# A change to a kernel

A Trainium2 kernel in Tile for eight cores. Each change is traced through the code before it is run; then its result is given, and at the end why.

## The inputs

From the reference program:

~~~python
D_MODEL = 1024
BATCH = 1
SEQ = 512
DEPTH = 1
N_META = 16
BLOCK = 128
PAD = BLOCK - N_META
CHUNK = 64
HG_HEADS = D_MODEL // 128
HG_DK = 128
HG_DV = 128
HG_KDIM = HG_HEADS * HG_DK
HG_WIDTH = HG_HEADS * HG_DV
DA_HEADS = D_MODEL // 128
DA_D = 64
DA_WIDTH = DA_HEADS * 2 * DA_D
ROPE_DIM = DA_D // 4
ROPE_THETA = 500000.0
EPS = 1e-6
PROJ_SIZES = (HG_KDIM, HG_KDIM, HG_WIDTH, HG_WIDTH,
              DA_WIDTH, DA_WIDTH, DA_WIDTH, DA_WIDTH, D_MODEL, D_MODEL)
PROJ_WIDTH = sum(PROJ_SIZES)
kernel_name = "hgrn2_diffattn_gated_hybrid"
_drawn_inputs = setup_float32
def setup_float32(seed: int = 0) -> dict:
    key = jax.random.key(0)
    ks = jax.random.split(key, 14)
    f32 = jnp.float32
    nrm = lambda k, shape, s: jax.random.normal(k, shape, f32) * s
    return {
        "x": nrm(ks[0], (BATCH, SEQ, D_MODEL), 1.0),
        "meta_tokens": nrm(ks[1], (N_META, D_MODEL), 1.0),
        "norm_g": 1.0 + nrm(ks[2], (DEPTH, D_MODEL), 0.02),
        "w_in": nrm(ks[3], (DEPTH, D_MODEL, PROJ_WIDTH), D_MODEL ** -0.5),
        "hg_lb_logits": nrm(ks[4], (DEPTH + 1, HG_KDIM), 0.5),
        "hg_norm_g": 1.0 + nrm(ks[5], (DEPTH, HG_DV), 0.02),
        "da_lambda": nrm(ks[6], (DEPTH, 4, DA_D), 0.1),
        "da_norm_g": 1.0 + nrm(ks[7], (DEPTH, 2 * DA_D), 0.02),
        "w_branch_a": nrm(ks[8], (DEPTH, HG_WIDTH, D_MODEL), HG_WIDTH ** -0.5),
        "w_branch_b": nrm(ks[9], (DEPTH, DA_WIDTH, D_MODEL), DA_WIDTH ** -0.5),
        "w_out": nrm(ks[10], (DEPTH, D_MODEL, D_MODEL), D_MODEL ** -0.5),
        "final_g": 1.0 + nrm(ks[11], (D_MODEL,), 0.02),
    }
def setup_float32(seed=0):
    import zlib
    import numpy as np
    out = dict(_drawn_inputs(seed))
    spreads = {}
    factors = {'norm_g': 3.44, 'hg_norm_g': 8.0, 'da_norm_g': 8.0, 'final_g': 2.827}
    for name, (base, spread) in spreads.items():
        noise = np.random.default_rng([zlib.crc32(name.encode()), seed]).standard_normal(out[name].shape)
        drawn = base * np.exp(spread * noise) if base else spread * noise
        out[name] = __import__('jax').numpy.asarray(drawn.astype(out[name].dtype))
    for name, factor in factors.items():
        out[name] = (out[name] * factor).astype(out[name].dtype)
    return out
def setup_inputs():
    return {k: jnp.asarray(v).astype(jnp.bfloat16) for k, v in setup_float32(0).items()}
~~~

## The kernel

This version passes the check below. Lines that stand in the diff are not repeated here, as marked.

~~~python
import math
import numpy as np
import ml_dtypes
import concourse.bass as bass
from concourse import mybir
F32 = mybir.dt.float32
BF = mybir.dt.bfloat16
ALU = mybir.AluOpType
ACT = mybir.ActivationFunctionType
AX = mybir.AxisListType
D = 1024
EPS = 1e-6
LAM_INIT = 0.8 - 0.6 * math.exp(-0.3 * 0)
GROUPS = [list(range(8))]
LV = 6
def input_shard_spec():
    return {}
def _constants():
    r = np.arange(128)
    neg = np.where(r[None, :] <= r[:, None], 0.0, -1e30).astype(np.float32)
    swap = np.zeros((128, 128), np.float32)
    half = 8
    inv = 500000.0 ** (-np.arange(half, dtype=np.float32) * 2.0 / 16)
    pos = np.arange(528, dtype=np.float32)
    ang = pos[:, None] * inv[None, :].astype(np.float32)
    cos, sin = np.cos(ang), np.sin(ang)
    c = np.ones((128, 528), np.float32)
    s = np.zeros((128, 528), np.float32)
    for b in (0, 64):
        for j in range(half):
            a, e = b + j, b + half + j
            c[a] = cos[:, j]
            c[e] = cos[:, j]
            s[a] = sin[:, j]
            s[e] = -sin[:, j]
            swap[e, a] = 1.0
            swap[a, e] = 1.0
    lm = np.zeros((128, LV, 32), np.float32)
    sp = (r % 32)[:, None]
    tt = np.arange(32)[None, :]
    lm[:, 0] = sp == tt
    for i, h in enumerate((1, 2, 4, 8, 16)):
        lm[:, i + 1] = (sp // (2 * h) == tt // (2 * h)) & ((sp // h) % 2 == 0) & ((tt // h) % 2 == 1)
    c1 = np.concatenate([neg, swap, lm.reshape(128, -1)], 1)
    c2 = np.concatenate([c, s], 1)
    return c1.astype(ml_dtypes.bfloat16), c2.astype(ml_dtypes.bfloat16)
def kernel(tc, ins, outs):
    nc = tc.nc
    x, meta, w_in = ins["x"], ins["meta_tokens"], ins["w_in"]
    out = outs[0]
    c1n, c2n = _constants()
    c1d = nc.inline_tensor(c1n, name="cst_a")
    c2d = nc.inline_tensor(c2n, name="cst_b")
    with (
        tc.sbuf_pool(name="sb", bufs=1) as sb,
        tc.sbuf_pool(name="rot", bufs=2) as rot,
        tc.psum_pool(name="pj", bufs=3) as pjp,
        tc.psum_pool(name="wk", bufs=5) as wkp,
    ):
        def pj():
            return pjp.tile([128, 512], F32, name="pj", tag="pj")
# ... lines 62 to 78 stand in the diff
        wt = {n: sb.tile([128, 8, 128], BF, name=f"w_{n}") for n in sec if n not in ("hi", "av")}
        wvv = sb.tile([128, 8, 256], BF, name="w_v")
        wt["hi"], wt["av"] = wvv[:, :, 0:128], wvv[:, :, 128:256]
# ... lines 82 to 97 stand in the diff
            load_w(n)
# ... lines 99 to 107 stand in the diff
        for t, n in ((wA, "w_branch_a"), (wB, "w_branch_b"), (wO, "w_out")):
            v = ins[n][0].rearrange("(k p) c -> p k c", p=128)
            for q in range(4):
                nc.sync.dma_start(out=t[:, 2 * q:2 * q + 2, :], in_=v[:, 2 * q:2 * q + 2, :])
        xr = sb.tile([64, D], BF, name="xr")
        nc.sync.dma_start(out=xr[:], in_=x[0, bass.ds(pid * 64, 64), :])
        fgr = sb.tile([128, 512], BF, name="fgr")
# ... lines 115 to 186 stand in the diff
        fa, fb, fnb = lbt[:, 1:2], lbt[:, 2:3], lbt[:, 3:4]
# ... lines 188 to 259 stand in the diff
            if h >= 16:
                nb = 512 // h
            off = F[h].shape[1] - nb
            Fh = F[h][:, off:].rearrange("p (b two) -> p b two", two=2)
            F[2 * h] = sb.tile([128, nb // 2], F32, name=f"F{2 * h}")
            (nc.vector if h == 1 else nc.gpsimd).tensor_mul(F[2 * h][:], Fh[:, :, 0], Fh[:, :, 1])
            ko = 0 if h < 16 else (16 if K[h].shape[1] == 528 else 0)
            kv = K[h][:, ko:].rearrange("p (b two h) -> p b two h", two=2, h=h)
# ... lines 268 to 275 stand in the diff
            Q[2 * h] = sb.tile([128, 512], BF, name=f"Q{2 * h}")
            qn = Q[2 * h][:].rearrange("p (b two h) -> p b two h", two=2, h=h)
            nc.vector.tensor_mul(qn[:, :, 1, :], qv[:, :, 1, :],
# ... lines 279 to 285 stand in the diff
            t = K[hh]
            return t[:, t.shape[1] - 512:]
        pa, pb = wk(), wk()
        lev = [(qd[:], ks(1)), (Q[1][:], ks(1)), (Q[2][:], ks(2)), (Q[4][:], ks(4)), (Q[8][:], ks(8)),
               (Q[16][:], ks(16))]
        for l, (qq, kk) in enumerate(lev):
            for c in range(4):
                for a in range(4):
                    j = 4 * c + a
                    dst = pa if l < 4 else pb
                    o = (l % 4) * 128 + c * 32
                    nc.tensor.matmul(dst[32 * a:32 * a + 32, o:o + 32], kk[:, 32 * j:32 * j + 32],
                                     qq[:, 32 * j:32 * j + 32], start=True, stop=True,
                                     tile_position=(0, 32 * a))
        for c in range(4):
            for a in (0, 2):
                j = 4 * c + a
                nc.tensor.matmul(pb[32 * a:32 * a + 32, 256 + c * 32:288 + c * 32], ks(32)[:, 32 * j:32 * j + 32],
                                 Q[32][:, 32 * j + 32:32 * j + 64], start=True, stop=True,
                                 tile_position=(0, 32 * a))
        ma = sb.tile([128, 4, 4, 32], BF, name="ma")
        mb = sb.tile([128, 2, 4, 32], BF, name="mb")
        for dst, src, l0, nl in ((ma, pa, 0, 4), (mb, pb, 4, 2)):
            nc.vector.tensor_mul(dst[:], src[:, 0:128 * nl].rearrange("p (l c t) -> p l c t", l=nl, c=4),
                                 lmask[:, l0:l0 + nl, :].unsqueeze(2).to_broadcast([128, nl, 4, 32]))
        nc.vector.tensor_add(ma[:, 0:2], ma[:, 0:2], ma[:, 2:4])
        nc.vector.tensor_add(ma[:, 0:2], ma[:, 0:2], mb[:])
        ATd = AT[:].rearrange("p s (t e) -> p (s t) e", e=32)
        for a in range(4):
            pr = slice(32 * a, 32 * a + 32)
            dview = ATd[pr, a::20, :]
            nc.vector.tensor_add(dview, ma[pr, 0], ma[pr, 1])
            if a in (0, 2):
                nc.scalar.copy(ATd[pr, a + 1::20, :], pb[pr, 256:384].rearrange("p (c t) -> p c t", c=4))
        p1, p2, p3 = wk(), wk(), wk()
        nc.tensor.matmul(p1[:, 0:128], ks(128)[:, 0:128], Q[128][:, 128:256], start=True, stop=True)
        nc.tensor.matmul(p1[:, 128:384], K[256][:, 0:128], Q[256][:, 256:512], start=True, stop=True)
        nc.tensor.matmul(p1[:, 384:512], ks(128)[:, 256:384], Q[128][:, 384:512], start=True, stop=True)
        nc.tensor.matmul(p2[:, 0:256], K[256][:, 128:256], Q[256][:, 256:512], start=True, stop=True)
# ... lines 325 to 332 stand in the diff
        for c in range(4):
            nc.vector.tensor_copy(AT[0:64, c, 128 * c + 64:128 * c + 128], p2[0:64, 256 + 64 * c:320 + 64 * c])
        ATm = sb.tile([128, 512], BF, name="ATm")
        nc.scalar.copy(ATm[:], p3[:])
        oA = wk()
        for i in range(4):
            o = oA[:, 128 * i:128 * i + 128]
# ... lines 340 to 384 stand in the diff
                else:
# ... lines 386 to 473 stand in the diff
                          in_=fin[64 * hh:64 * hh + 64, :, :])
~~~

## The check

Each version is built for the chip and then run in the instruction-level simulator with its race detector on. The run must end, and the outputs must be finite and agree with the reference within bounds. A version can fail by a data race, a semaphore race, a deadlock, NaN or inf, wrong values, a read of memory that it has not written, or a refusal by the build. The simulator fills memory that was never written with NaN and refuses most reads of bytes that still belong to an earlier tile. Tile gives a tile its slot at its first write; tiles of one tag take their slots in the order in which the code first writes them, while other ready work may be reordered; a deadlock over slots is found when the kernel is built. The race detector takes semaphore waits and drains, with what follows from them, as order. Queue order serves between TensorE's matmuls and transposes, except in the row-tile case below; on another engine it does not order a compute instruction's write after an earlier compute instruction's read, whatever the distance. It also counts as data races, when nothing orders them, two engines on one PSUM bank and 32-partition quadrant, reads included; two matmuls from different row tiles of one tiling mode into one bank and quadrant; and two Pool instructions in which different Q7 cores both read or both write the same 16 partitions, the cores being counted from each operand's start partition. A wait on an engine's compute instruction covers its earlier compute instructions. Most reads of SBUF or PSUM bytes last written under another tensor's name are refused, padding included.

## Change 1, to the kernel above

~~~diff
--- before.py
+++ after.py
@@ -62,17 +62,19 @@
         def wk(shape=(128, 512), dt=F32):
             return wkp.tile(list(shape), dt, name="wk", tag="wk")
         xs = [sb.tile([128, D], BF, name=f"x{j}") for j in range(4)]
-        mt = sb.tile([16, D], BF, name="mt")
+        mt = sb.tile([128, D], BF, name="mt")
+        nc.vector.memset(mt[:], 0.0)
         for j in range(4):
             nc.sync.dma_start(out=xs[j][:], in_=x[0, 128 * j:128 * (j + 1), :])
-        sm = sb.tile([12, 128], BF, name="sm")
-        nc.scalar.dma_start(out=sm[0:8, :], in_=ins["norm_g"][0, :].rearrange("(k p) -> k p", p=128))
-        nc.scalar.dma_start(out=mt[:], in_=meta[:, :])
+        sm = sb.tile([8, 128], BF, name="sm")
+        nc.scalar.dma_start(out=sm[:], in_=ins["norm_g"][0, :].rearrange("(k p) -> k p", p=128))
         ident = sb.tile([128, 128], BF, name="ident")
         nc.gpsimd.memset(ident[:], 0.0)
         nc.gpsimd.affine_select(out=ident[:], in_=ident[:], compare_op=ALU.not_equal, fill=1.0, base=0,
                                 pattern=[[-1, 128]], channel_multiplier=1)
         ident = ident[:]
+        mhalf = sb.tile([128, 8], F32, name="mhalf")
+        nc.gpsimd.memset(mhalf[:], -0.5)
         pid = nc.sync.partition_id()
         wv = w_in[0].rearrange("(k p) c -> p k c", p=128)
         sec = dict(hq=0, hf=1, hi=2, hz=3, aq=4, ak=5, av=6, az=7, ga=8, gb=9)
@@ -82,16 +84,22 @@
         def load_w(n):
             nc.sync.dma_start(out=wt[n][:, :, :], in_=wv[:, :, bass.ds(pid * 128 + sec[n] * 1024, 128)])
         load_w("hf")
-        nc.sync.dma_start(out=sm[8:10, :], in_=ins["hg_lb_logits"][:, bass.ds(pid * 128, 128)])
-        nc.gpsimd.dma_start(out=sm[10:11, :], in_=ins["hg_norm_g"][:, :])
-        nc.gpsimd.dma_start(out=sm[11:12, :], in_=ins["da_norm_g"][:, :])
+        for a in range(4):
+            nc.gpsimd.dma_start(out=mt[32 * a + 16:32 * a + 32, :], in_=meta[:, :])
+        sm2 = sb.tile([4, 128], BF, name="sm2")
+        nc.sync.dma_start(out=sm2[0:2, :], in_=ins["hg_lb_logits"][:, bass.ds(pid * 128, 128)])
+        nc.gpsimd.dma_start(out=sm2[2:3, :], in_=ins["hg_norm_g"][:, :])
+        nc.gpsimd.dma_start(out=sm2[3:4, :], in_=ins["da_norm_g"][:, :])
+        lamr = sb.tile([128, 256], BF, name="lamr")
+        nc.gpsimd.dma_start(
+            out=lamr[:], in_=ins["da_lambda"][0].rearrange("a b -> (a b)").unsqueeze(0).to_broadcast([128, 256]))
         load_w("hq")
         load_w("ak")
-        load_w("aq")
         c1 = sb.tile([128, 256 + LV * 32], BF, name="c1")
         c2 = sb.tile([128, 1056], BF, name="c2")
+        nc.sync.dma_start(out=c2[:], in_=c2d[:, :])
         nc.sync.dma_start(out=c1[:], in_=c1d[:, :])
-        nc.sync.dma_start(out=c2[:], in_=c2d[:, :])
+        load_w("aq")
         load_w("hi")
         load_w("av")
         for n in ("hz", "ga", "gb", "az"):
@@ -99,9 +107,6 @@
         neg, swap = c1[:, 0:128], c1[:, 128:256]
         lmask = c1[:, 256:].rearrange("p (l t) -> p l t", l=LV)
         cosT, sinT = c2[:, 0:528], c2[:, 528:1056]
-        lamr = sb.tile([128, 256], BF, name="lamr")
-        nc.gpsimd.dma_start(
-            out=lamr[:], in_=ins["da_lambda"][0].rearrange("a b -> (a b)").unsqueeze(0).to_broadcast([128, 256]))
         wA = sb.tile([128, 8, D], BF, name="wA")
         wB = sb.tile([128, 8, D], BF, name="wB")
         wO = sb.tile([128, 8, D], BF, name="wO")
@@ -115,72 +120,76 @@
         for hf_ in range(2):
             nc.sync.dma_start(out=fgr[64 * hf_:64 * hf_ + 64, :],
                               in_=ins["final_g"][512 * hf_:512 * hf_ + 512].unsqueeze(0).to_broadcast([64, 512]))
-        mhalf = sb.tile([128, 8], F32, name="mhalf")
-        nc.gpsimd.memset(mhalf[:], -0.5)
         warm = sb.tile([128, 1], F32, name="warm")
         nc.scalar.activation(warm[:], mhalf[:, 0:1], ACT.Exp)
-        warm2 = sb.tile([128, 1], F32, name="warm2")
-        one1 = sb.tile([128, 1], F32, name="one1")
-        nc.gpsimd.memset(one1[:], 1.0)
-        nc.gpsimd.tensor_tensor(out=warm2[:], in0=one1[:], in1=mhalf[:, 0:1], op=ALU.pow)
         wz = sb.tile([128, 512], BF, name="wz")
         nc.vector.memset(wz[:], 0.0)
+        ones = sb.tile([128, 128], F32, name="ones")
+        nc.vector.memset(ones[:], 1.0)
         pwm = wk()
-        for _ in range(14):
+        for _ in range(5):
             nc.tensor.matmul(pwm[:], wz[:, 0:128], wz[:], start=True, stop=True)
+        uT = sb.tile([128, 8, 512], BF, name="uT")
+        uTm = sb.tile([128, 8, 32], BF, name="uTm")
+        cols = sb.tile([128, 12], F32, name="cols")
         ss = sb.tile([128, 10], F32, name="ss")
         rs = sb.tile([128, 5], F32, name="rs")
-        xh = [sb.tile([128, D], BF, name=f"xh{j}") for j in range(4)]
-        mh = sb.tile([16, D], BF, name="mh")
-        uT = sb.tile([128, 8, 640], BF, name="uT")
-        pst = wk([128, 128], BF)
-        cols = sb.tile([128, 12], F32, name="cols")
-        nc.tensor.transpose(pst[:, 0:8], sm[0:8, :], ident[0:8, 0:8])
-        nc.vector.tensor_copy(cols[:, 0:8], pst[:, 0:8])
+        dgr = sb.tile([128, 5, 128], F32, name="dgr")
+        pst = wk([128, 8], BF)
+        nc.tensor.transpose(pst[:], sm[:], ident[0:8, 0:8])
+        nc.vector.tensor_copy(cols[:, 0:8], pst[:])
         NA = 512
-        tiles = [(xs[0], xh[0], 128, 0), (mt, mh, 16, 4)] + [(xs[j], xh[j], 128, j) for j in (1, 2, 3)]
-        for src, dst, n, j in tiles:
-            s0, s1 = ss[0:n, 2 * j:2 * j + 1], ss[0:n, 2 * j + 1:2 * j + 2]
-            r_ = rs[0:n, j:j + 1]
-            nc.scalar.activation(dst[0:n, 0:NA], src[0:n, 0:NA], ACT.Square, scale=1.0 / 32, accum_out=s0)
-            nc.vector.tensor_tensor_reduce(dst[0:n, NA:], src[0:n, NA:], src[0:n, NA:], 1.0 / D, EPS, ALU.mult,
-                                           ALU.add, s1)
-            nc.vector.tensor_add(s0, s0, s1)
-            nc.gpsimd.tensor_tensor(out=r_, in0=s0, in1=mhalf[0:n, 0:1], op=ALU.pow)
-            nc.vector.tensor_scalar(dst[0:n, :], src[0:n, :], r_, None, ALU.mult)
-            if n == 128:
-                pt = wk([128, 8, 128], BF)
-                for k in range(8):
-                    nc.tensor.transpose(pt[:, k, :], dst[:, 128 * k:128 * k + 128], ident)
-                c0 = 128 + 128 * j
-                nc.vector.tensor_mul(uT[:, 0:5, c0:c0 + 128], pt[:, 0:5, :],
-                                     cols[:, 0:5].unsqueeze(2).to_broadcast([128, 5, 128]))
-                for k in range(5, 8):
-                    nc.scalar.activation(uT[:, k, c0:c0 + 128], pt[:, k, :], ACT.Copy, scale=cols[:, k:k + 1])
-            else:
-                pt = wk([128, 8, 16], BF)
-                for k in range(8):
-                    nc.tensor.transpose(pt[:, k, :], dst[0:16, 128 * k:128 * k + 128], ident[0:16, 0:16])
-                nc.vector.tensor_mul(uT[:, :, 112:128], pt[:],
-                                     cols[:, 0:8].unsqueeze(2).to_broadcast([128, 8, 16]))
-        nc.gpsimd.memset(uT[:, :, 0:112], 0.0)
-        AT = sb.tile([128, 4, 512], BF, name="AT")
-        for c in range(4):
-            nc.gpsimd.memset(AT[:, c, 128 * c:128 * c + 128], 0.0)
-        Km = sb.tile([128, 128], BF, name="Km")
-        nc.gpsimd.memset(Km[:, 0:112], 0.0)
-        P = [[sb.tile([128, 128 + 128 * (i + 1)], BF, name=f"P{i}{h}") for h in range(2)] for i in range(4)]
-        for i in range(4):
-            for h in range(2):
-                nc.gpsimd.memset(P[i][h][:, 0:112], 0.0)
-        pair = sb.tile([128, 128], F32, name="pair")
-        for a in range(2):
-            for b in range(2):
-                nc.gpsimd.tensor_copy(pair[64 * a:64 * a + 64, 64 * b:64 * b + 64],
-                                      ident[64 * a:64 * a + 64, 64 * a:64 * a + 64])
-        pst2 = wk([128, 128], BF)
-        nc.tensor.transpose(pst2[:, 0:12], sm[0:12, :], ident[0:12, 0:12])
-        nc.vector.tensor_copy(cols[:, 8:12], pst2[:, 8:12])
+        NV = 5
+        def tpose(j):
+            pt = wk([128, 8, 128], BF)
+            for k in range(8):
+                nc.tensor.transpose(pt[:, k, :], xs[j][:, 128 * k:128 * k + 128], ident)
+            c = slice(128 * j, 128 * j + 128)
+            nc.vector.tensor_mul(uT[:, 0:NV, c], pt[:, 0:NV, :],
+                                 cols[:, 0:NV].unsqueeze(2).to_broadcast([128, NV, 128]))
+            for k in range(NV, 8):
+                nc.scalar.activation(uT[:, k, c], pt[:, k, :], ACT.Copy, scale=cols[:, k:k + 1])
+        def stats(src, j):
+            junk = rot.tile([128, 512], BF, name="jk1", tag="jk1")
+            junk2 = rot.tile([128, 512], BF, name="jk2", tag="jk2")
+            s0, s1 = ss[:, 2 * j:2 * j + 1], ss[:, 2 * j + 1:2 * j + 2]
+            nc.scalar.activation(junk[:], src[:, 0:NA], ACT.Square, scale=1.0 / 32, accum_out=s0)
+            nc.vector.tensor_tensor_reduce(junk2[:], src[:, NA:], src[:, NA:], 1.0 / D, EPS, ALU.mult, ALU.add, s1)
+        def rstd(j):
+            s0, s1 = ss[:, 2 * j:2 * j + 1], ss[:, 2 * j + 1:2 * j + 2]
+            nc.gpsimd.tensor_add(s0, s0, s1)
+            nc.gpsimd.tensor_tensor(out=rs[:, j:j + 1], in0=s0, in1=mhalf[:, 0:1], op=ALU.pow)
+            nc.vector.tensor_scalar(dgr[:, j, :], ident, rs[:, j:j + 1], None, ALU.mult)
+        for j in range(4):
+            tpose(j)
+        pt = wk([128, 8, 32], BF)
+        for k in range(8):
+            nc.tensor.transpose(pt[:, k, :], mt[0:32, 128 * k:128 * k + 128], ident[0:32, 0:32])
+        nc.vector.tensor_mul(uTm[:], pt[:], cols[:, 0:8].unsqueeze(2).to_broadcast([128, 8, 32]))
+        for j in range(4):
+            stats(xs[j], j)
+            rstd(j)
+        stats(mt, 4)
+        rstd(4)
+        def proj(n, with_meta=False):
+            ps = pj()
+            pm = wk([128, 16]) if with_meta else None
+            for k in range(8):
+                nc.tensor.matmul(ps[:], wt[n][:, k, :], uT[:, k, :], start=k == 0, stop=k == 7)
+                if with_meta:
+                    nc.tensor.matmul(pm[:], wt[n][:, k, :], uTm[:, k, 16:32], start=k == 0, stop=k == 7)
+            return ps, pm
+        rb = sb.tile([128, 528], F32, name="rb")
+        prb, prm = wk(), wk([128, 32])
+        for j in range(4):
+            nc.tensor.matmul(prb[:, 128 * j:128 * j + 128], ones[:], dgr[:, j, :], start=True, stop=True)
+        nc.tensor.matmul(prm[:], ones[0:32, :], dgr[0:32, 4, 0:32], start=True, stop=True)
+        nc.scalar.copy(rb[:, 16:528], prb[:])
+        nc.scalar.copy(rb[:, 0:16], prm[:, 16:32])
+        rbs = rb[:, 16:528]
+        pst2 = wk([128, 4], BF)
+        nc.tensor.transpose(pst2[:], sm2[:], ident[0:4, 0:4])
+        nc.vector.tensor_copy(cols[:, 8:12], pst2[:])
         lbt = sb.tile([128, 4], F32, name="lbt")
         nc.vector.tensor_sub(lbt[:, 0:1], cols[:, 8:9], cols[:, 9:10])
         nc.scalar.activation(lbt[:, 0:1], lbt[:, 0:1], ACT.Tanh, scale=0.5)
@@ -188,72 +197,71 @@
         nc.vector.tensor_scalar(fa, lbt[:, 0:1], 0.25, 0.75, ALU.mult, ALU.add)
         nc.vector.tensor_scalar(fb, lbt[:, 0:1], -0.25, 0.25, ALU.mult, ALU.add)
         nc.vector.tensor_scalar(fnb, lbt[:, 0:1], 0.25, -0.25, ALU.mult, ALU.add)
-        gcol = sb.tile([128, 2], F32, name="gcol")
-        nc.vector.tensor_scalar(gcol[:, 0:1], cols[:, 10:11], 0.5, None, ALU.mult)
-        nc.vector.tensor_scalar(gcol[:, 1:2], cols[:, 11:12], 0.5 * (1.0 - LAM_INIT), None, ALU.mult)
-        lamp = sb.tile([128, 2, 64], F32, name="lamp")
-        lams = sb.tile([128, 4], F32, name="lams")
-        nlam = lams[:, 3:4]
-        def lam_calc():
-            lr = lamr[:].rearrange("p (a b c) -> p a b c", a=2, b=2)
-            nc.vector.tensor_mul(lamp[:], lr[:, :, 0, :], lr[:, :, 1, :])
-            nc.vector.tensor_reduce(lams[:, 0:2], lamp[:], axis=AX.X, op=ALU.add)
-            nc.scalar.activation(lams[:, 0:2], lams[:, 0:2], ACT.Exp)
-            nc.vector.tensor_sub(lams[:, 2:3], lams[:, 1:2], lams[:, 0:1])
-            nc.vector.tensor_scalar(lams[:, 3:4], lams[:, 2:3], -LAM_INIT, None, ALU.add)
-        def proj(n, with_meta=False):
-            ps = pj()
-            pm = wk([128, 16]) if with_meta else None
-            for k in range(8):
-                nc.tensor.matmul(ps[:], wt[n][:, k, :], uT[:, k, 128:640], start=k == 0, stop=k == 7)
-                if with_meta:
-                    nc.tensor.matmul(pm[:], wt[n][:, k, :], uT[:, k, 112:128], start=k == 0, stop=k == 7)
-            return ps, pm
         ps, pm = proj("hf", True)
         th = sb.tile([128, 528], F32, name="th")
-        nc.scalar.activation(th[:, 0:16], pm[:], ACT.Tanh, scale=0.5)
-        nc.scalar.activation(th[:, 16:528], ps[:], ACT.Tanh, scale=0.5)
+        nc.vector.tensor_mul(th[:, 0:16], pm[:], rb[:, 0:16])
+        nc.vector.tensor_mul(th[:, 16:528], ps[:], rbs)
+        nc.scalar.activation(th[:], th[:], ACT.Tanh, scale=0.5)
         F = {1: sb.tile([128, 528], F32, name="F1")}
         K = {1: sb.tile([128, 528], BF, name="K1")}
         nc.vector.tensor_scalar(F[1][:], th[:], fb, fa, ALU.mult, ALU.add)
-        nc.vector.tensor_scalar(K[1][:], th[:], fnb, fb, ALU.mult, ALU.add)
+        nc.scalar.activation(K[1][:], th[:], ACT.Identity, scale=fnb, bias=fb)
         ps, _ = proj("hq")
         qd = sb.tile([128, 512], BF, name="qd")
-        nc.scalar.copy(qd[:], ps[:])
+        nc.vector.tensor_mul(qd[:], ps[:], rbs)
         Q = {1: sb.tile([128, 512], BF, name="Q1")}
-        nc.vector.tensor_mul(Q[1][:], ps[:], F[1][:, 16:528])
+        nc.vector.tensor_mul(Q[1][:], qd[:], F[1][:, 16:528])
+        cosr = sb.tile([128, 528], F32, name="cosr")
+        sinr = sb.tile([128, 528], F32, name="sinr")
+        nc.gpsimd.tensor_mul(cosr[:], rb[:], cosT)
+        nc.gpsimd.tensor_mul(sinr[:], rb[:], sinT)
         qk = {}
         for n, scl in (("ak", 1.0), ("aq", 0.125)):
             ps, pm = proj(n, n == "ak")
             w = 528 if n == "ak" else 512
-            o = 528 - w
-            r0 = sb.tile([128, w], BF, name=f"raw_{n}")
-            nc.scalar.mul(r0[:, w - 512:w], ps[:], scl)
+            m0 = w - 512
+            a = sb.tile([128, w], BF, name=f"ra_{n}")
+            b = sb.tile([128, w], BF, name=f"rb_{n}")
+            nc.vector.tensor_mul(b[:, m0:], ps[:], sinr[:, 16:528])
+            nc.vector.tensor_mul(a[:, m0:], ps[:], cosr[:, 16:528])
+            r = sb.tile([128, w], BF, name=f"rot_{n}")
+            psw = wk()
+            nc.tensor.matmul(psw[:], swap, b[:, m0:], start=True, stop=False)
+            nc.tensor.matmul(psw[:], ident, a[:, m0:], start=False, stop=True)
+            nc.scalar.mul(r[:, m0:], psw[:], scl)
             if pm is not None:
-                nc.scalar.copy(r0[:, 0:16], pm[:])
-            b = sb.tile([128, w], BF, name=f"rb_{n}")
-            nc.vector.tensor_mul(b[:], r0[:], sinT[:, o:528])
-            a = sb.tile([128, w], BF, name=f"ra_{n}")
-            nc.vector.tensor_mul(a[:], r0[:], cosT[:, o:528])
-            psw = wk()
-            nc.tensor.matmul(psw[:], swap, b[:, w - 512:w], start=True, stop=True)
-            r = sb.tile([128, w], BF, name=f"rot_{n}")
-            nc.vector.tensor_add(r[:, w - 512:w], a[:, w - 512:w], psw[:])
-            if pm is not None:
+                nc.vector.tensor_mul(b[:, 0:16], pm[:], sinr[:, 0:16])
+                nc.vector.tensor_mul(a[:, 0:16], pm[:], cosr[:, 0:16])
                 psw2 = wk([128, 16])
-                nc.tensor.matmul(psw2[:], swap, b[:, 0:16], start=True, stop=True)
-                nc.vector.tensor_add(r[:, 0:16], a[:, 0:16], psw2[:])
+                nc.tensor.matmul(psw2[:], swap, b[:, 0:16], start=True, stop=False)
+                nc.tensor.matmul(psw2[:], ident, a[:, 0:16], start=False, stop=True)
+                nc.scalar.copy(r[:, 0:16], psw2[:])
             qk[n] = r
         qT, kT = qk["aq"], qk["ak"]
         V = sb.tile([128, 5, 256], BF, name="V")
-        for rb in range(0, 5, 2):
+        for rb_ in (0, 2):
             pv = pj()
-            nb = min(2, 5 - rb)
-            for b in range(nb):
+            for b in range(2):
                 for k in range(8):
-                    nc.tensor.matmul(pv[:, 256 * b:256 * b + 256], uT[:, k, 128 * (rb + b):128 * (rb + b) + 128],
+                    nc.tensor.matmul(pv[:, 256 * b:256 * b + 256], uT[:, k, 128 * (rb_ + b):128 * (rb_ + b) + 128],
                                      wvv[:, k, :], start=k == 0, stop=k == 7)
-            nc.scalar.copy(V[:, rb:rb + nb, :], pv[:, 0:256 * nb].rearrange("p (a b) -> p a b", b=256))
+            for b in range(2):
+                nc.scalar.mul(V[:, rb_ + b + 1, :], pv[:, 256 * b:256 * b + 256], rs[:, rb_ + b:rb_ + b + 1])
+        pv = wk()
+        for k in range(8):
+            a = k % 4
+            nc.tensor.matmul(pv[32 * a:32 * a + 32, 0:256], uTm[:, k, :], wvv[:, k, :], start=k < 4, stop=k >= 4,
+                             tile_position=(0, 32 * a))
+        nc.scalar.mul(V[:, 0, :], pv[:, 0:256], rs[:, 4:5])
+        AT = sb.tile([128, 4, 512], BF, name="AT")
+        for c in range(4):
+            nc.gpsimd.memset(AT[:, c, 128 * c:128 * c + 128], 0.0)
+        Km = sb.tile([128, 4, 32], BF, name="Km")
+        nc.gpsimd.memset(Km[:, :, 0:16], 0.0)
+        P = [[sb.tile([128, 128 + 128 * (i + 1)], BF, name=f"P{i}{h}") for h in range(2)] for i in range(4)]
+        for i in range(4):
+            for h in range(2):
+                nc.gpsimd.memset(P[i][h][:, 0:128].rearrange("p (a t) -> p a t", a=4)[:, :, 0:16], 0.0)
         h = 1
         while h < 256:
             nb = F[h].shape[1]
@@ -268,8 +276,7 @@
             nkb = kv.shape[1]
             K[2 * h] = sb.tile([128, nkb * 2 * h], BF, name=f"K{2 * h}")
             kn = K[2 * h][:].rearrange("p (b two h) -> p b two h", two=2, h=h)
-            nc.vector.tensor_mul(kn[:, :, 0, :], kv[:, :, 0, :],
-                                 Fh[:, :, 1].unsqueeze(2).to_broadcast([128, nkb, h]))
+            nc.gpsimd.tensor_mul(kn[:, :, 0, :], kv[:, :, 0, :], Fh[:, :, 1].unsqueeze(2).to_broadcast([128, nkb, h]))
             nc.scalar.copy(kn[:, :, 1, :], kv[:, :, 1, :])
             so = (nb - 512 // h) // 2
             qv = Q[h][:].rearrange("p (b two h) -> p b two h", two=2, h=h)
@@ -279,7 +286,8 @@
                                  Fh[:, so:, 0].unsqueeze(2).to_broadcast([128, 256 // h, h]))
             nc.scalar.copy(qn[:, :, 0, :], qv[:, :, 0, :])
             h *= 2
-        nc.gpsimd.tensor_copy(Km[:, 112:128], K[16][:, 0:16])
+        nc.gpsimd.tensor_copy(Km[:, :, 16:32], K[16][:, 0:16].unsqueeze(1).to_broadcast([128, 4, 16]))
+        Kmb = Km[:].rearrange("p a t -> p (a t)")
         Q512 = sb.tile([128, 256], BF, name="Q512")
         nc.vector.tensor_scalar(Q512[:], Q[256][:, 256:512], F[256][:, 0:1], None, ALU.mult)
         def ks(hh):
@@ -325,8 +333,8 @@
         for c in range(4):
             nc.tensor.matmul(p2[0:64, 256 + 64 * c:320 + 64 * c], ks(64)[:, 128 * c:128 * c + 64],
                              Q[64][:, 128 * c + 64:128 * c + 128], start=True, stop=True)
-        nc.tensor.matmul(p3[:, 0:256], Km[:], Q[256][:, 0:256], start=True, stop=True)
-        nc.tensor.matmul(p3[:, 256:512], Km[:], Q512[:], start=True, stop=True)
+        nc.tensor.matmul(p3[:, 0:256], Kmb, Q[256][:, 0:256], start=True, stop=True)
+        nc.tensor.matmul(p3[:, 256:512], Kmb, Q512[:], start=True, stop=True)
         nc.scalar.copy(AT[:, 0, 128:512], p1[:, 0:384])
         nc.scalar.copy(AT[:, 2, 384:512], p1[:, 384:512])
         nc.scalar.copy(AT[:, 1, 256:512], p2[:, 0:256])
@@ -340,45 +348,95 @@
             nc.tensor.matmul(o, ATm[:, 128 * i:128 * i + 128], V[:, 0, 0:128], start=True, stop=False)
             for s in range(i + 1):
                 nc.tensor.matmul(o, AT[:, s, 128 * i:128 * i + 128], V[:, s + 1, 0:128], start=False, stop=s == i)
-        def silu_part(n, name):
-            ps, _ = proj(n)
-            t = rot.tile([128, 512], BF, name="tz", tag="tz")
-            nc.scalar.activation(t[:], ps[:], ACT.Tanh, scale=0.5)
-            z = sb.tile([128, 512], BF, name=name)
-            nc.vector.scalar_tensor_tensor(z[:], t[:], 1.0, ps[:], ALU.add, ALU.mult)
-            return z
-        lam_calc()
+        gcol = sb.tile([128, 2], F32, name="gcol")
+        nc.vector.tensor_scalar(gcol[:, 0:1], cols[:, 10:11], 0.5, None, ALU.mult)
+        nc.vector.tensor_scalar(gcol[:, 1:2], cols[:, 11:12], 0.5 * (1.0 - LAM_INIT), None, ALU.mult)
+        lamp = sb.tile([128, 2, 64], F32, name="lamp")
+        lams = sb.tile([128, 4], F32, name="lams")
+        nlam = lams[:, 3:4]
+        lr = lamr[:].rearrange("p (a b c) -> p a b c", a=2, b=2)
+        nc.vector.tensor_mul(lamp[:], lr[:, :, 0, :], lr[:, :, 1, :])
+        nc.vector.tensor_reduce(lams[:, 0:2], lamp[:], axis=AX.X, op=ALU.add)
+        nc.scalar.activation(lams[:, 0:2], lams[:, 0:2], ACT.Exp)
+        nc.vector.tensor_sub(lams[:, 2:3], lams[:, 1:2], lams[:, 0:1])
+        nc.vector.tensor_scalar(lams[:, 3:4], lams[:, 2:3], -LAM_INIT, None, ALU.add)
+        sg = sb.tile([128, 8, 2, 64], BF, name="sg")
+        sgr = sb.tile([128, 8, 2, 64], BF, name="sgr")
+        snd = [sb.tile([128, 8, 64], BF, name=f"snd{n}") for n in "AB"]
+        rcv = [sb.tile([128, 8, 64], BF, name=f"rcv{n}") for n in "AB"]
+        fo = sb.tile([128, 512], BF, name="fo")
+        fin = sb.tile([128, 8, 512], BF, name="fin")
         nm = sb.tile([128, 8, 2], F32, name="nm")
         ls = sb.tile([128, 8, 2], F32, name="ls")
         nc.gpsimd.memset(ls[:], 0.0)
         dg = sb.tile([128, 8, 128], BF, name="dg")
-        oB = wk()
+        ob = sb.tile([128, 2, 512], BF, name="ob")
+        stt = sb.tile([128, 2, 4], F32, name="stt")
+        dd = sb.tile([128, 2, 4, 128], BF, name="dd")
+        rsqd = 128.0 ** -0.5
+        def head_norm(o, br, i):
+            junk = rot.tile([128, 128], BF, name="junk", tag="junk")
+            q_ = slice(128 * i, 128 * i + 128)
+            st = stt[:, br, i:i + 1]
+            nc.scalar.activation(junk[:], o, ACT.Square, scale=rsqd, accum_out=st)
+            nc.vector.tensor_copy(ob[:, br, q_], o)
+            nc.gpsimd.tensor_scalar(st, st, EPS, None, ALU.add)
+            nc.gpsimd.tensor_tensor(out=st, in0=st, in1=mhalf[:, 0:1], op=ALU.pow)
+            nc.vector.tensor_scalar(dd[:, br, i, :], ident, st, None, ALU.mult)
+        def gate(T, br, z, i0, n):
+            sl = slice(128 * i0, 128 * (i0 + n))
+            nc.vector.scalar_tensor_tensor(snd[br][:, 2 * i0:2 * (i0 + n), :].rearrange("p s f -> p (s f)"), T,
+                                           gcol[:, br:br + 1], z[:, sl], ALU.mult, ALU.mult)
+        def silu_part(n, name):
+            ps, _ = proj(n)
+            zr = rot.tile([128, 512], F32, name="zr", tag="zr")
+            nc.vector.tensor_mul(zr[:], ps[:], rbs)
+            t = rot.tile([128, 512], BF, name="tz", tag="tz")
+            nc.scalar.activation(t[:], zr[:], ACT.Tanh, scale=0.5)
+            z = sb.tile([128, 512], BF, name=name)
+            nc.vector.scalar_tensor_tensor(z[:], t[:], 1.0, zr[:], ALU.add, ALU.mult)
+            return z
+        zA = silu_part("hz", "zA")
+        TA = wk()
         for i in range(4):
+            q_ = slice(128 * i, 128 * i + 128)
+            head_norm(oA[:, q_], 0, i)
+            nc.tensor.matmul(TA[:, q_], ob[:, 0, q_], dd[:, 0, i, :], start=True, stop=True)
+        gate(TA[:], 0, zA, 0, 4)
+        oBs = {}
+        def attn_block(i):
             nk = 128 * (i + 1)
             q_ = slice(128 * i, 128 * i + 128)
             mtile = wk([128, 32]) if i == 3 else None
+            off = 0 if i == 3 else 16
+            Ss = [wk(), wk()]
+            mc = [mtile[:, 16 * h:16 * h + 16] if i == 3 else Ss[h][:, 0:16] for h in range(2)]
             for h in range(2):
                 hp = slice(64 * h, 64 * h + 64)
-                S = wk()
+                nc.tensor.matmul(mc[h], qT[hp, q_], kT[hp, 0:16], start=True, stop=True)
+            for h in range(2):
+                hp = slice(64 * h, 64 * h + 64)
+                nc.tensor.matmul(Ss[h][:, off:off + nk], qT[hp, q_], kT[hp, 16:16 + nk], start=True, stop=False)
+            for h in range(2):
+                nc.tensor.matmul(Ss[h][:, off + nk - 128:off + nk], ident, neg, start=False, stop=True)
+            for h in range(2):
+                S, mcols = Ss[h], mc[h]
                 idx = 2 * i + h
-                off = 0 if i == 3 else 16
-                mcols = mtile[:, 16 * h:16 * h + 16] if i == 3 else S[:, 0:16]
-                nc.tensor.matmul(mcols, qT[hp, q_], kT[hp, 0:16], start=True, stop=True)
-                nc.tensor.matmul(S[:, off:off + nk], qT[hp, q_], kT[hp, 16:16 + nk], start=True, stop=False)
-                nc.tensor.matmul(S[:, off + nk - 128:off + nk], ident, neg, start=False, stop=True)
                 if i < 3:
                     nc.vector.tensor_reduce(nm[:, idx, 0:1], S[:, 0:nk + 16], axis=AX.X, op=ALU.max, negate=True)
                     nc.scalar.activation(P[i][h][:, 112:128 + nk], S[:, 0:nk + 16], ACT.Exp, bias=nm[:, idx, 0:1],
                                          accum_out=ls[:, idx, 0:1])
                 else:
+                    nc.vector.tensor_reduce(nm[:, idx, 1:2], mcols, axis=AX.X, op=ALU.max, negate=True)
                     nc.vector.tensor_reduce(nm[:, idx, 0:1], S[:], axis=AX.X, op=ALU.max, negate=True)
-                    nc.vector.tensor_reduce(nm[:, idx, 1:2], mcols, axis=AX.X, op=ALU.max, negate=True)
                     nc.vector.tensor_tensor(nm[:, idx, 0:1], nm[:, idx, 0:1], nm[:, idx, 1:2], op=ALU.min)
                     nc.scalar.activation(P[i][h][:, 112:128], mcols, ACT.Exp, bias=nm[:, idx, 0:1],
                                          accum_out=ls[:, idx, 1:2])
                     nc.scalar.activation(P[i][h][:, 128:640], S[:], ACT.Exp, bias=nm[:, idx, 0:1],
                                          accum_out=ls[:, idx, 0:1])
                     nc.vector.tensor_add(ls[:, idx, 0:1], ls[:, idx, 0:1], ls[:, idx, 1:2])
+                pm_ = P[i][h][:, 0:128].rearrange("p (a t) -> p a t", a=4)
+                nc.gpsimd.tensor_copy(pm_[:, 0:3, 16:32], pm_[:, 3:4, 16:32].to_broadcast([128, 3, 16]))
                 nc.vector.reciprocal(ls[:, idx, 0:1], ls[:, idx, 0:1])
                 if h == 0:
                     nc.vector.tensor_scalar(dg[:, idx, :], ident, ls[:, idx, 0:1], None, ALU.mult)
@@ -386,88 +444,83 @@
                     nc.vector.tensor_scalar(dg[:, idx, :], ident, ls[:, idx, 0:1], nlam, ALU.mult, ALU.mult)
             PTs = sb.tile([128, 128 * (i + 2)], BF, name=f"PT{i}")
             pt = wk()
-            for b in range(i + 2):
-                if b == 4:
-                    pt2 = wk([128, 128])
+            pt2 = wk([128, 128]) if i == 3 else None
+            for b in range(i + 1, -1, -1):
                 tgt = pt[:, 128 * b:128 * b + 128] if b < 4 else pt2[:]
                 for h in range(2):
-                    nc.tensor.matmul(tgt, P[i][h][:, 128 * b:128 * b + 128], dg[:, 2 * i + h, :], start=h == 0,
-                                     stop=h == 1)
+                    l_ = P[i][h][:, 128 * b:128 * b + 128]
+                    nc.tensor.matmul(tgt, l_, dg[:, 2 * i + h, :], start=h == 0, stop=h == 1)
             nb = min(4, i + 2)
-            nc.vector.tensor_copy(PTs[:, 0:128 * nb], pt[:, 0:128 * nb])
+            nc.scalar.copy(PTs[:, 0:128 * nb], pt[:, 0:128 * nb])
             if i == 3:
-                nc.scalar.copy(PTs[:, 512:640], pt2[:])
+                nc.vector.tensor_copy(PTs[:, 512:640], pt2[:])
+            o = wk([128, 2, 128])
             for b in range(i + 2):
-                nc.tensor.matmul(oB[:, q_], PTs[:, 128 * b:128 * b + 128], V[:, b, 128:256], start=b == 0,
+                nc.tensor.matmul(o[:, 0, :], PTs[:, 128 * b:128 * b + 128], V[:, b, 128:256], start=b == 0,
                                  stop=b == i + 1)
-        zA = silu_part("hz", "zA")
-        sg = sb.tile([128, 8, 2, 64], BF, name="sg")
+            head_norm(o[:, 0, :], 1, i)
+            nc.tensor.matmul(o[:, 1, :], ob[:, 1, q_], dd[:, 1, i, :], start=True, stop=True)
+            return o
+        oB = {i: attn_block(i) for i in (3, 2, 1)}
+        zB = silu_part("az", "zB")
+        oB[0] = attn_block(0)
+        for i in (3, 2, 1, 0):
+            gate(oB[i][:, 1, :], 1, zB, i, 1)
         for ab, n in enumerate(("ga", "gb")):
             ps, _ = proj(n)
+            zr = rot.tile([128, 512], F32, name="zr", tag="zr")
+            nc.vector.tensor_mul(zr[:], ps[:], rbs)
             t = rot.tile([128, 512], BF, name="tg", tag="tz")
-            nc.scalar.activation(t[:], ps[:], ACT.Tanh, scale=0.5)
+            nc.scalar.activation(t[:], zr[:], ACT.Tanh, scale=0.5)
             nc.vector.tensor_scalar(sg[:, :, ab, :], t[:].rearrange("p (s f) -> p s f", s=8), 0.5, 0.5, ALU.mult,
                                     ALU.add)
-        sgr = sb.tile([128, 8, 2, 64], BF, name="sgr")
-        def exchange(dst, src):
-            with tc.collective(replica_groups=GROUPS, shared_outs=[dst], sems=1) as cc:
-                inc = cc.remote_dma_broadcast_einops(dst, src, remote_sem=cc.sems[0], rearrange="R p S f -> S p R f")
-                cc.wait_inc(cc.sems[0], inc, acquire=[dst])
-        exchange(sgr[:].rearrange("p r a f -> p r (a f)"), sg[:].rearrange("p r a f -> p r (a f)"))
-        zB = silu_part("az", "zB")
-        def finish(o, z, g, name):
-            st = sb.tile([128, 4], F32, name=f"st{name}")
-            junk = rot.tile([128, 512], BF, name="junk", tag="junk")
-            ob = sb.tile([128, 512], BF, name=f"ob{name}")
-            for i in range(4):
-                nc.scalar.activation(junk[:, 128 * i:128 * i + 128], o[:, 128 * i:128 * i + 128], ACT.Square,
-                                     accum_out=st[:, i:i + 1])
-            nc.vector.tensor_copy(ob[:], o[:])
-            nc.vector.tensor_scalar(st[:], st[:], 1.0 / 128, EPS, ALU.mult, ALU.add)
-            nc.gpsimd.tensor_tensor(out=st[:], in0=st[:], in1=mhalf[:, 0:4], op=ALU.pow)
-            dd = sb.tile([128, 4, 128], BF, name=f"dd{name}")
-            T = wk()
-            for i in range(4):
-                nc.vector.tensor_scalar(dd[:, i, :], ident, st[:, i:i + 1], None, ALU.mult)
-                nc.tensor.matmul(T[:, 128 * i:128 * i + 128], ob[:, 128 * i:128 * i + 128], dd[:, i, :], start=True,
-                                 stop=True)
-            snd = sb.tile([128, 8, 64], BF, name=f"snd{name}")
-            nc.vector.scalar_tensor_tensor(snd[:].rearrange("p s f -> p (s f)"), T[:], g, z[:], ALU.mult, ALU.mult)
-            rcv = sb.tile([128, 8, 64], BF, name=f"rcv{name}")
-            exchange(rcv[:], snd[:])
-            return rcv
-        gA = finish(oA, zA, gcol[:, 0:1], "A")
-        gB = finish(oB, zB, gcol[:, 1:2], "B")
-        m_ = [sb.tile([128, 8, 64], BF, name=f"m{ab}") for ab in range(2)]
-        for ab, (gt, w) in enumerate(((gA, wA), (gB, wB))):
-            y = wk()
-            for dblk in range(8):
+        pair = sb.tile([128, 128], F32, name="pair")
+        for a in range(2):
+            for b in range(2):
+                nc.gpsimd.tensor_copy(pair[64 * a:64 * a + 64, 64 * b:64 * b + 64],
+                                      ident[64 * a:64 * a + 64, 64 * a:64 * a + 64])
+        m_ = sb.tile([128, 8, 64], BF, name="m")
+        mA = sb.tile([128, 8, 64], BF, name="mA")
+        mB = sb.tile([128, 8, 64], BF, name="mB")
+        def branch(ab, half, dst):
+            w = (wA, wB)[ab]
+            y = wk([128, 4, 64])
+            for d in range(4):
                 for k in range(8):
-                    nc.tensor.matmul(y[:, 64 * dblk:64 * dblk + 64], w[:, k, 128 * dblk:128 * dblk + 128],
-                                     gt[:, k, :], start=k == 0, stop=k == 7)
-            nc.vector.tensor_mul(m_[ab][:], y[:].rearrange("p (s f) -> p s f", s=8), sgr[:, :, ab, :])
-        nc.vector.tensor_add(m_[0][:], m_[0][:], m_[1][:])
-        po = wk()
-        h2 = po[:]
-        for k in range(-1, 8):
-            for hh in range(2):
-                pr = slice(64 * hh, 64 * hh + 64)
-                cs = slice(512 * hh, 512 * hh + 512)
-                l_, r_ = (ident[0:64, 0:64], xr[:, cs]) if k < 0 else (m_[0][:, k, :], wO[:, k, cs])
-                nc.tensor.matmul(po[pr, :], l_, r_, start=k < 0, stop=k == 7, tile_position=(0, 64 * hh))
-        fs = sb.tile([128, 2], F32, name="fs")
-        junk = rot.tile([128, 512], BF, name="junk2", tag="junk")
-        nc.scalar.activation(junk[:], h2, ACT.Square, accum_out=fs[:, 0:1])
-        pf = wk([128, 2])
-        nc.tensor.matmul(pf[:, 0:1], pair[:], fs[:, 0:1], start=True, stop=True)
-        nc.vector.tensor_scalar(fs[:, 1:2], pf[:, 0:1], 1.0 / D, EPS, ALU.mult, ALU.add)
-        nc.gpsimd.tensor_tensor(out=fs[:, 1:2], in0=fs[:, 1:2], in1=mhalf[:, 0:1], op=ALU.pow)
-        fo = sb.tile([128, 512], BF, name="fo")
-        nc.vector.scalar_tensor_tensor(fo[:], h2, fs[:, 1:2], fgr[:], ALU.mult, ALU.mult)
-        fin = sb.tile([128, 8, 512], BF, name="fin")
-        with tc.collective(replica_groups=GROUPS, shared_outs=[fin[:]], sems=1) as cc:
-            inc = cc.remote_dma_broadcast_einops(fin[:], fo[:], remote_sem=cc.sems[0], repeat="R p f -> S p R f")
-            cc.wait_inc(cc.sems[0], inc, acquire=[fin[:]])
+                    c = 128 * (4 * half + d)
+                    nc.tensor.matmul(y[:, d, :], w[:, k, c:c + 128], rcv[ab][:, k, :], start=k == 0, stop=k == 7)
+            hs = slice(4 * half, 4 * half + 4)
+            nc.vector.tensor_mul(dst[:, hs, :], y[:], sgr[:, hs, ab, :])
+        with tc.collective(replica_groups=GROUPS, shared_outs=[rcv[0][:], rcv[1][:], sgr[:], fin[:]], sems=4) as cc:
+            def swap_rows(dst, src, i):
+                inc = cc.remote_dma_broadcast_einops(dst, src, remote_sem=cc.sems[i], rearrange="R p S f -> S p R f")
+                cc.wait_inc(cc.sems[i], inc, acquire=[dst])
+            swap_rows(rcv[0][:], snd[0][:], 0)
+            swap_rows(sgr[:].rearrange("p r a f -> p r (a f)"), sg[:].rearrange("p r a f -> p r (a f)"), 1)
+            swap_rows(rcv[1][:], snd[1][:], 2)
+            for half in range(2):
+                branch(0, half, mA)
+            for half in range(2):
+                branch(1, half, mB)
+                hs = slice(4 * half, 4 * half + 4)
+                nc.vector.tensor_add(m_[:, hs, :], mA[:, hs, :], mB[:, hs, :])
+            po = wk()
+            for k in range(-1, 8):
+                for hh in range(2):
+                    pr = slice(64 * hh, 64 * hh + 64)
+                    cs = slice(512 * hh, 512 * hh + 512)
+                    l_, r_ = (ident[0:64, 0:64], xr[:, cs]) if k < 0 else (m_[:, k, :], wO[:, k, cs])
+                    nc.tensor.matmul(po[pr, :], l_, r_, start=k < 0, stop=k == 7, tile_position=(0, 64 * hh))
+            fs = sb.tile([128, 2], F32, name="fs")
+            junk = rot.tile([128, 512], BF, name="jk3", tag="jk1")
+            nc.scalar.activation(junk[:], po[:], ACT.Square, scale=1.0 / 32, accum_out=fs[:, 0:1])
+            pf = wk([128, 2])
+            nc.tensor.matmul(pf[:, 0:1], pair[:], fs[:, 0:1], start=True, stop=True)
+            nc.vector.tensor_scalar(fs[:, 1:2], pf[:, 0:1], EPS, None, ALU.add)
+            nc.gpsimd.tensor_tensor(out=fs[:, 1:2], in0=fs[:, 1:2], in1=mhalf[:, 0:1], op=ALU.pow)
+            nc.vector.scalar_tensor_tensor(fo[:], po[:], fs[:, 1:2], fgr[:], ALU.mult, ALU.mult)
+            inc = cc.remote_dma_broadcast_einops(fin[:], fo[:], remote_sem=cc.sems[3], repeat="R p f -> S p R f")
+            cc.wait_inc(cc.sems[3], inc, acquire=[fin[:]])
         for hh in range(2):
             eng = nc.sync if hh == 0 else nc.scalar
             eng.dma_start(out=out[0, :, 512 * hh:512 * hh + 512].rearrange("(r p) f -> p r f", p=64),
~~~

### Trace

1. The diff, in order.
- Hunk 1: `mt` becomes [128, D], memset to zero. `sm` becomes [8, 128]. `mhalf` moves up.
- Hunk 2: four DMAs write `mt[32a+16:32a+32]`; new `sm2` [4, 128]; `lamr` moves; the `c2`, `c1` and `aq` loads are reordered.
- Hunk 4: x is transposed raw into `uT` [128, 8, 512] and `uTm` [128, 8, 32]. The rstd goes into `rs`, `dgr`, and the broadcast row `rb`.
- Hunk 5: projections are scaled by `rb`; rotation accumulates in PSUM; `V[:, 0]` comes from four column tiles; `Km` and `P` repeat the meta block four times.
- Hunks 6 to 8: a K product moves to Pool; `Kmb` feeds `p3`.
- Hunk 9: `head_norm`, `gate` and `attn_block` are defined, with score matmuls interleaved over the heads.
- Last hunk: one collective with four semaphores; `branch` in halves.

2. Is `mt` fully written? `nc.vector.memset(mt[:], 0.0)` covers 128 rows. The DMAs then fill rows 16:32, 48:64, 80:96 and 112:128. The meta transpose reads `mt[0:32]`, so `uTm` columns 0:16 are zero and 16:32 hold the meta tokens. `sm2` rows 0:2, 2:3 and 3:4 are all loaded before its transpose of four rows.

3. Does normalisation survive the move? For a zero row, s0 = 0 and s1 = EPS, so rs = 1000, which is finite. `dgr[:, j, :]` is diag(rs). Against `ones` the matmul gives rs[n] on every partition, so `prb` holds 512 token factors. `prm` uses K = 32, and its columns 16:32 are the meta factors, copied to `rb[:, 0:16]`. The token columns 16:528 match `th` and `cosr`. The norm gain is applied per feature in `uT`, so a later per-token factor commutes with the projection.

4. Does the split `V[:, 0]` sum correctly? For k = 0, a = 0 starts; k = 3, a = 3 starts; k = 4, a = 0 stops; k = 7, a = 3 stops. Quadrant a thus holds k = a and k = a + 4. The start flags clear only their own quadrant, as the Trainium skill's PSUM page says of zero regions. `P` and `Km` repeat the meta columns at 16:32 of each block of 32, so the contraction adds the four partials. `P` columns 112:128 are block 3, and the Pool copy fills blocks 0 to 2. Columns 0:16 of each block are memset. The values add up.

5. Rotation: `swap` on b with start=True, stop=False, then `ident` on a with start=False, over the same 512 columns. Both have K = 128, and the second adds where the first set the bits. 0.125 is applied on evacuation. `psw2` does the same over 16 columns.

6. Can the five `wk` slots lock? `pa`, `pb`, `p1`, `p2`, `p3` make five, all released by multiplies and copies that need no further `wk` tile. `oA` and `TA` make two. In block 3 `mtile`, `Ss[0]` and `Ss[1]` are live, then `pt2`, `pt`, then `o`. The three o tiles of blocks 3, 2 and 1 stay live until `gate`, which is written after `attn_block(0)`. In block 0, three plus two score tiles make five. The score tiles are freed by their reductions and exps before `pt` and `o` are needed: three plus two again. `zB` uses `pj`. No cycle appears.

7. Two engines on one bank: `head_norm` has ScalarE and VectorE both read `o`. Both are accesses to one tile, which the framework serialises by bank. The matmul to `o[:, 1, :]` has start=True and clears bits of the finished group only, leaving data in place.

8. The score matmuls now. `for h in range(2): ... nc.tensor.matmul(mc[h], qT[hp, q_], kT[hp, 0:16], ...)`. `hp` is 0:64 for h = 0 and 64:128 for h = 1. Both have K = 64, so the first runs on the row tile at row 0 and the second on the row tile at row 64, in one tiling mode. For i < 3, `mc[h]` is `Ss[h][:, 0:16]`, and the two heads write different tiles and therefore different banks. The S matmuls, row tile 0 into `Ss[0]` and row tile 64 into `Ss[1]`, likewise.

9. For i = 3, `mc = [mtile[:, 0:16], mtile[:, 16:32]]`. One `mtile` is one bank, and both outputs span all four quadrants. Head 0 writes it from row tile 0 and head 1 from row tile 64. Is there anything between them? In the removed code each head ran its meta matmul, its S matmul, and then `ident` with `neg`, a K = 128 matmul using all rows, before head 1's meta matmul. In the new code the two meta matmuls are neighbours; the S matmuls and the `neg` matmuls come later.

10. Could a wait fall between them? Only the first of the two needs a slot for `mtile`; the second needs the same `qT` and `kT`. No reader of `mtile` stands between, so no engine is waited for. Queue order is what remains, and the check says it does not serve across row tiles. The Trainium skill's PSUM page says different row tiles may not access the same bank at the same time, software must keep them apart, and that such a pair raises a collision or gives wrong sums. The framework does not add a wait for these two TensorE instructions. Disjoint columns do not help, since the bank and quadrant count.

11. Remaining places, briefly. `pair` is written before its matmul, with both operands on matching partitions. The `po` writes use column tiles 0 and 64, which are different quadrants. `branch` reads `rcv` and `sgr` after their `wait_inc` with acquire. `gate` takes one PSUM input. The collective uses a separate semaphore per exchange, and `fo` is written before the last send.

12. The weighing: arithmetic, slots and initialisation close. The pair in step 9 is unordered under the expected issue order, and is met in block 3, the first attention block, before any output. The forecast is a data race: two matmuls from row tiles 0 and 64 into the bank of `mtile`.

Verdict before the run: it fails with a data race (chance of passing: 12 in 100).

### Result

The version failed with a data race.

~~~text
concourse.bass_interp.WorkerRaceCondition: Worker process crashed during simulation: 1 (exit code 1), 2 (exit code 1), 3 (exit code 1), 4 (exit code 1), 5 (exit code 1), 6 (exit code 1), 7 (exit code 1), 8 (exit code 1)
Worker 1 raised bass_rust.PsumBankConflict: PSUM bank conflict (core 0): PE WRITE(wk_775) and the earlier PE WRITE(wk_775) both use PSUM bank 6, partitions 0-31, and nothing orders them: the earlier instruction is PE instruction #575 and engine PE is only synchronized with PE instructions through #559. PSUM collision: two Tensor Engine matmuls from different row tiles (stationary operands at SBUF partitions 0 and 64, tiling mode 64x128) write the same PSUM bank quadrant (partitions 0-127 and 0-127) without ordering. The PE array runs different row tiles of one tiling mode concurrently; on trn2 [cut]
Prior Instruction I-778 :  PE Matmult out=[dt.float32@wk_775_set:[[32, 128], [1, 16]]] in=[dt.bfloat16@rot_ak_382_set:[[528, 64], [1, 16]], dt.bfloat16@rot_aq_406_set+384:[[512, 64], [1, 128]]] start_tensor_calc=True stop_tensor_calc=True tile_size=(64, 128) tile_position=(0, 0) ldweights=False  layer=timed_kernel
Current Instruction I-779 :  PE Matmult out=[dt.float32@wk_775_set+16:[[32, 128], [1, 16]]] in=[dt.bfloat16@rot_ak_382_set+33792:[[528, 64], [1, 16]], dt.bfloat16@rot_aq_406_set+33152:[[512, 64], [1, 128]]] start_tensor_calc=True stop_tensor_calc=True tile_size=(64, 128) tile_position=(64, 0) ldweights=False  update:S[PE_88]+=9 layer=timed_kernel
Prior Instruction Traceback:
File "kernel.py", line 464, in kernel
oB = {i: attn_block(i) for i in (3, 2, 1)}
File "kernel.py", line 416, in attn_block
nc.tensor.matmul(mc[h], qT[hp, q_], kT[hp, 0:16], start=True, stop=True)
~~~

## Trying a fix

Steps 9 and 10 found it. I-778 and I-779 are the two `mc[h]` matmuls of block 3, at `tile_position` (0, 0) and (64, 0), into columns 0:16 and 16:32 of `wk_775`, bank 6. Each head needs its own bank for its meta scores.

~~~diff
--- before.py
+++ after.py
@@ -408,8 +408,8 @@
             nk = 128 * (i + 1)
             q_ = slice(128 * i, 128 * i + 128)
-            mtile = wk([128, 32]) if i == 3 else None
+            mts = [wk([128, 16]), wk([128, 16])] if i == 3 else None
             off = 0 if i == 3 else 16
             Ss = [wk(), wk()]
-            mc = [mtile[:, 16 * h:16 * h + 16] if i == 3 else Ss[h][:, 0:16] for h in range(2)]
+            mc = [mts[h][:] if i == 3 else Ss[h][:, 0:16] for h in range(2)]
             for h in range(2):
                 hp = slice(64 * h, 64 * h + 64)
~~~

Two live tiles occupy two banks, so the neighbouring row tiles no longer meet, and the interleaving stays. Block 3 now holds four score tiles; `pt2` takes the fifth slot, and `pt` and `o` wait for reductions and exps that need no further `wk` tile. PSUM still uses eight banks. Slots should not lock. The larger doubt is a later fault, in the collective or the head norms of `attn_block`, which the stopped run never reached. Chance of passing: 80 in 100.

The patched version passed the check.

The run confirms that separate meta tiles end the race and that the four score tiles of block 3 neither lock the slots nor disturb the values; the patched version was not run on a chip. The patch cures the fault. It keeps the heads interleaved and gives up only the sharing of one bank, so block 3 holds one more `wk` slot. The printed code shows no second place to mend.

## Why change 1 failed

The rule is that two matmuls from different row tiles of one tiling mode may not write one PSUM bank and quadrant unordered. It stands in the check and in the Trainium skill's PSUM page, and disjoint columns do not matter.

The passing kernel shared `mtile` too, but there head 0's reductions and exps that read `mtile` came between the heads; that likely kept them apart (not run separately).

On a chip the PSUM page reports error 1004 for such writes at 4 or more fp32 columns, and these have 16.

The trace in hindsight. The forecast was right, with the right cause. Steps 8 to 10 decided it, and they hold.

Step 6's finding of no lock over the slots is borne out, since such a deadlock is found when the kernel is built and this version reached the simulator. The first run stopped at the race and so showed nothing of the arithmetic in steps 3 to 5. The patched version leaves those lines as they were, and its outputs agreed with the reference within bounds.

To carry over. When a change regroups matmuls from per-head order into loops over heads, check whether matmuls from different row tiles of one tiling mode, such as K = 64 matmuls at partitions 0 and 64, now write one PSUM bank and quadrant with nothing that orders them. Disjoint columns do not separate them; separate tiles that are live together do, and an order between the two would also meet the rule.
